# A change to a kernel

A Trainium2 kernel in Tile. Each change is traced through the code before it is run; then its result is given, and at the end why.

## The reference

~~~python
import math
import jax, jax.numpy as jnp
from jax import lax
import numpy as np
D_MODEL = 1024
BATCH = 1
SEQ = 1024
DEPTH = 1
S5_WIDTH = D_MODEL // 2
S5_GROUP = 16
S5_GROUPS = S5_WIDTH // S5_GROUP
S5_STATE = 64
ATTN_HEADS = 8
HEAD_DIM = 64
ATTN_WIDTH = ATTN_HEADS * HEAD_DIM
Q_BLOCK = 128
FFN_HIDDEN = int(math.ceil(8 * D_MODEL / 3 / 256)) * 256
N_ADA = 6
RMS_EPS = 1e-6
IN_SIZES = (S5_WIDTH, ATTN_WIDTH, ATTN_WIDTH, ATTN_WIDTH, D_MODEL, D_MODEL)
IN_SPLITS = tuple(int(s) for s in np.cumsum(IN_SIZES)[:-1])
IN_WIDTH = int(sum(IN_SIZES))
kernel_name = "hybrid_s5_stickbreaking_adaln_block"
def rmsnorm(x, g):
    xf = x.astype(jnp.float32)
    xf = xf * lax.rsqrt(jnp.mean(xf * xf, axis=-1, keepdims=True) + RMS_EPS)
    return (xf * g.astype(jnp.float32)).astype(x.dtype)
def modulate(h, shift, scale):
    return h * (1.0 + scale) + shift
def _linear_recurrence(e1, e2):
    a1, b1 = e1
    a2, b2 = e2
    return a2 * a1, a2 * b1 + b2
def s5_branch(u, lam_re, lam_im, log_dt, b_re, b_im, c_re, c_im, d_skip, w_glu, b_glu):
    bsz, seq, _ = u.shape
    uf = u.astype(jnp.float32).reshape(bsz, seq, S5_GROUPS, S5_GROUP)
    lam = lax.complex(lam_re.astype(jnp.float32), lam_im.astype(jnp.float32))
    dt = jnp.exp(log_dt.astype(jnp.float32))[:, None]
    lam_bar = jnp.exp(lam * dt)
    b = lax.complex(b_re.astype(jnp.float32), b_im.astype(jnp.float32))
    b_bar = ((lam_bar - 1.0) / lam)[..., None] * b
    bu = jnp.einsum('btgi,gpi->btgp', uf.astype(jnp.complex64), b_bar)
    a = jnp.broadcast_to(lam_bar, bu.shape)
    _, states = lax.associative_scan(_linear_recurrence, (a, bu), axis=1)
    cmat = lax.complex(c_re.astype(jnp.float32), c_im.astype(jnp.float32))
    y = jnp.einsum('btgp,gip->btgi', states, cmat).real + d_skip.astype(jnp.float32) * uf
    y = jax.nn.gelu(y.reshape(bsz, seq, S5_WIDTH))
    y = y * jax.nn.sigmoid(y @ w_glu.astype(jnp.float32) + b_glu.astype(jnp.float32))
    return y.astype(u.dtype)
def stick_breaking_attention(q, k, v):
    bsz, seq, _ = q.shape
    n_blocks = seq // Q_BLOCK
    scale = 1.0 / math.sqrt(HEAD_DIM)
    qh = q.astype(jnp.float32).reshape(bsz, n_blocks, Q_BLOCK, ATTN_HEADS, HEAD_DIM)
    qh = qh.transpose(1, 0, 3, 2, 4)
    kh = k.astype(jnp.float32).reshape(bsz, seq, ATTN_HEADS, HEAD_DIM).transpose(0, 2, 1, 3)
    vh = v.astype(jnp.float32).reshape(bsz, seq, ATTN_HEADS, HEAD_DIM).transpose(0, 2, 1, 3)
    starts = jnp.arange(n_blocks, dtype=jnp.int32) * Q_BLOCK
    key_pos = jnp.arange(seq, dtype=jnp.int32)[None, :]
    def one_block(args):
        qb, t0 = args
        z = jnp.einsum('bhqd,bhkd->bhqk', qb, kh) * scale
        q_pos = t0 + jnp.arange(Q_BLOCK, dtype=jnp.int32)[:, None]
        mask = key_pos < q_pos
        log_not = jnp.where(mask, jax.nn.log_sigmoid(-z), 0.0)
        suffix = lax.cumsum(log_not, axis=3, reverse=True) - log_not
        weights = jnp.where(mask, jnp.exp(jax.nn.log_sigmoid(z) + suffix), 0.0)
        return jnp.einsum('bhqk,bhkd->bhqd', weights, vh)
    out = lax.map(one_block, (qh, starts))
    out = out.transpose(1, 0, 3, 2, 4).reshape(bsz, seq, ATTN_WIDTH)
    return out.astype(q.dtype)
def setup_inputs(seed: int = 0) -> dict:
    key = jax.random.key(seed)
    ks = jax.random.split(key, 26)
    f32 = jnp.float32
    D, L, G, P, GS = D_MODEL, DEPTH, S5_GROUPS, S5_STATE, S5_GROUP
    def nrm(k, shape, s):
        return jax.random.normal(k, shape, f32) * s
    return {
        "x": nrm(ks[0], (BATCH, SEQ, D), 1.0),
        "c": nrm(ks[1], (BATCH, D), 1.0),
        "w_ada": nrm(ks[2], (L, D, N_ADA * D), 0.1 * D ** -0.5),
        "b_ada": nrm(ks[3], (L, N_ADA * D), 0.1),
        "norm1_g": 1.0 + nrm(ks[4], (L, D), 0.01),
        "w_in": nrm(ks[5], (L, D, IN_WIDTH), D ** -0.5),
        "lam_re": -0.5 + nrm(ks[6], (L, G, P), 0.01),
        "lam_im": jnp.pi * jnp.arange(P, dtype=f32)[None, None, :] + nrm(ks[7], (L, G, P), 0.01),
        "log_dt": jax.random.uniform(ks[8], (L, G), f32, math.log(1e-3), math.log(1e-1)),
        "b_re": nrm(ks[9], (L, G, P, GS), (2.0 * GS) ** -0.5),
        "b_im": nrm(ks[10], (L, G, P, GS), (2.0 * GS) ** -0.5),
        "c_re": nrm(ks[11], (L, G, GS, P), (2.0 * P) ** -0.5),
        "c_im": nrm(ks[12], (L, G, GS, P), (2.0 * P) ** -0.5),
        "d_skip": nrm(ks[13], (L, G, GS), 1.0),
        "w_glu": nrm(ks[14], (L, S5_WIDTH, S5_WIDTH), S5_WIDTH ** -0.5),
        "b_glu": nrm(ks[15], (L, S5_WIDTH), 0.02),
        "w_a": nrm(ks[16], (L, S5_WIDTH, D), S5_WIDTH ** -0.5),
        "w_b": nrm(ks[17], (L, ATTN_WIDTH, D), ATTN_WIDTH ** -0.5),
        "w_o": nrm(ks[18], (L, D, D), D ** -0.5),
        "norm2_g": 1.0 + nrm(ks[19], (L, D), 0.01),
        "w_ffn_gate": nrm(ks[20], (L, D, FFN_HIDDEN), D ** -0.5),
        "w_ffn_up": nrm(ks[21], (L, D, FFN_HIDDEN), D ** -0.5),
        "w_ffn_down": nrm(ks[22], (L, FFN_HIDDEN, D), FFN_HIDDEN ** -0.5),
        "norm_f_g": 1.0 + nrm(ks[23], (D,), 0.01),
    }
def reference(x, c, w_ada, b_ada, norm1_g, w_in, lam_re, lam_im, log_dt, b_re, b_im, c_re, c_im,
              d_skip, w_glu, b_glu, w_a, w_b, w_o, norm2_g, w_ffn_gate, w_ffn_up, w_ffn_down, norm_f_g):
    cond = jax.nn.silu(c)
    for l in range(DEPTH):
        mod = (cond @ w_ada[l] + b_ada[l])[:, None, :]
        sh1, sc1, g1, sh2, sc2, g2 = jnp.split(mod, N_ADA, axis=-1)
        h = modulate(rmsnorm(x, norm1_g[l]), sh1, sc1)
        proj = h @ w_in[l]
        u, q, k, v, gate_a, gate_b = jnp.split(proj, IN_SPLITS, axis=-1)
        y_a = s5_branch(u, lam_re[l], lam_im[l], log_dt[l], b_re[l], b_im[l], c_re[l], c_im[l],
                        d_skip[l], w_glu[l], b_glu[l]) @ w_a[l]
        y_b = stick_breaking_attention(q, k, v) @ w_b[l]
        merged = (jax.nn.sigmoid(gate_a) * y_a + jax.nn.sigmoid(gate_b) * y_b) @ w_o[l]
        x = x + g1 * merged
        h = modulate(rmsnorm(x, norm2_g[l]), sh2, sc2)
        ffn = (jax.nn.silu(h @ w_ffn_gate[l]) * (h @ w_ffn_up[l])) @ w_ffn_down[l]
        x = x + g2 * ffn
    return rmsnorm(x, norm_f_g)
_drawn_inputs = setup_inputs
def setup_inputs(seed=0):
    import zlib
    import numpy as np
    out = dict(_drawn_inputs(seed))
    spreads = {}
    factors = {'norm1_g': 8.0,
     'lam_re': 64.0,
     'lam_im': 64.0,
     'log_dt': 64.0,
     'b_re': 64.0,
     'b_im': 64.0,
     'c_re': 64.0,
     'c_im': 64.0,
     'd_skip': 2.8,
     'w_glu': 8.0,
     'b_glu': 64.0,
     'norm2_g': 32.291,
     'norm_f_g': 32.829}
    for name, (base, spread) in spreads.items():
        noise = np.random.default_rng([zlib.crc32(name.encode()), seed]).standard_normal(out[name].shape)
        drawn = base * np.exp(spread * noise) if base else spread * noise
        out[name] = __import__('jax').numpy.asarray(drawn.astype(out[name].dtype))
    for name, factor in factors.items():
        out[name] = (out[name] * factor).astype(out[name].dtype)
    return out
~~~

## The kernel

This version passes the check below. Parts that the changes do not touch are left out, as marked.

~~~python
import math
from contextlib import ExitStack
import concourse.bass as bass
import concourse.tile as tile
from concourse import mybir
from concourse._compat import with_exitstack
from concourse.masks import make_identity
F32 = mybir.dt.float32
F32R = mybir.dt.float32r
I32 = mybir.dt.int32
AF = mybir.ActivationFunctionType
ALU = mybir.AluOpType
PSUM = bass.MemoryType.PSUM
# ... lines 14 to 22 left out
class S5:
    def __init__(self, tc, pool, work, psum, ident, lam_reT, lam_imT, log_dtT, b_re, b_im, c_re, c_im, d_skip):
        self.tc, self.nc = tc, tc.nc
        self.pool, self.work, self.psum, self.ident = pool, work, psum, ident
# ... lines 27 to 60 left out
        nc, pool, work = self.nc, self.pool, self.work
# ... lines 62 to 67 left out
        dt, ar, th, n, r = (tmp() for _ in range(5))
# ... lines 69 to 95 left out
        s2 = an
        self.wr = wr = pool.tile([128, 16, 8], F32, name="wr")
# ... lines 98 to 101 left out
        s2, cn, sn = s2[:, :, 0], wr[:, :, 0], wi[:, :, 0]
# ... lines 103 to 159 left out
        self.C = pool.tile([128, 32, 16], F32, name="C")
# ... lines 161 to 172 left out
        ps = self.psum.tile([128, 512], F32, name="s5a")
# ... lines 174 to 176 left out
        nc, pool, work = self.nc, self.pool, self.work
        v, gp = nc.vector, nc.gpsimd
# ... lines 179 to 181 left out
        tn = work.tile([128, 4, 128], F32, name="tn", bufs=2)
# ... lines 183 to 244 left out
    def run(self, m, tabs, u_src, y_dst):
        nc, work = self.nc, self.work
        v = nc.vector
        tc_, tn, inj, o, tz = tabs
# ... lines 249 to 252 left out
        ps = []
# ... lines 254 to 262 left out
        gr = self.scr([4, 128])
# ... lines 264 to 275 left out
        h = work.tile([128, 4, 2, 128], F32, name="h")
        nc.gpsimd.memset(h[:, :, :, 0:1], 0.0)
        a, b = slice(0, 127), slice(1, 128)
        gp = nc.gpsimd.tensor_tensor
        tt(m1[:, :, a], gr[:, :, a], tc_[:, :, a], ALU.mult)
        tt(m2[:, :, a], gi[:, :, a], tn[:, :, a], ALU.mult)
        m3 = self.scr([4, 128])
        m4 = self.scr([4, 128])
        gp(m3[:, :, a], gi[:, :, a], tc_[:, :, a], ALU.mult)
        gp(m4[:, :, a], gr[:, :, a], tn[:, :, a], ALU.mult)
        for g in range(2):
            q = slice(64 * g, 64 * g + 64)
            tt(h[0:64, :, g, b], m1[q, :, a], m2[q, :, a], ALU.subtract)
            tt(h[64:128, :, g, b], m3[q, :, a], m4[q, :, a], ALU.add)
        y = work.tile([128, 8, 128], F32, name="y")
        for hf in range(2):
            p = self.psum.tile([128, 512], F32, name="s5a")
# ... lines 293 to 299 left out
        for j in range(8):
            eng = nc.sync if j % 2 else nc.scalar
            eng.dma_start(out=y_dst.rearrange("(g i) j c -> j i g c", i=16)[j], in_=y[16 * j:16 * j + 16])
P = 128
KT = 8
MASKED = -1.0e30
PRODUCTS = ((0, 0), (0, 1), (1, 0))
class Block:
    def __init__(self, tc, ins, out):
        self.tc, self.nc = tc, tc.nc
        self.i, self.out = ins, out
        self.turn = 0
    def pool(self, name, bufs=1, space=None, side="left"):
# ... lines 313 to 327 stand in the diff
        (lo_eng or nc.vector).tensor_tensor(l, st, h.bitcast(F32), ALU.subtract)
        return h, l
    def rstd(self, pool, ss, n):
        nc = self.nc
        v = pool.tile([P, n], F32, name="rv")
# ... lines 333 to 339 stand in the diff
            nc.vector.tensor_tensor(a, a, v, ALU.mult)
# ... lines 341 to 346 stand in the diff
        make_identity(nc, self.ident)
        self.identr = const.tile([P, P], F32R, name="identr")
        nc.vector.tensor_copy(self.identr, self.ident)
        mask = const.tile([P, P], F32, name="mask")
# ... lines 351 to 353 left out
        self.maskr = const.tile([P, P], F32R, name="maskr")
        nc.vector.tensor_copy(self.maskr, mask)
        self.ones = const.tile([P, 1], F32, name="ones")
        nc.vector.memset(self.ones, 1.0)
        rows = const.tile([P, P], F32, name="rows")
        ld = const.tile([16, 2], F32, name="ld")
# ... lines 360 to 364 left out
        for a, n, k in ((48, "norm1_g", 8), (56, "norm2_g", 8), (64, "b_ada", 48), (112, "b_glu", 4)):
            nc.scalar.dma_start(out=rows[a:a + k], in_=i[n].rearrange("o (k p) -> (o k) p", p=P))
        self.cols = const.tile([P, P], F32, name="cols")
        ps = self.mm.tile([P, 512], F32, name="mm")
        nc.tensor.transpose(ps[:, 0:P], rows, self.ident)
        nc.vector.tensor_copy(self.cols, ps[:, 0:P])
# ... lines 371 to 421 stand in the diff
        n = kts * 3
        j = 0
        for k in range(kts):
            for a, b in PRODUCTS:
                self.nc.tensor.matmul(ps, lhsT=w[a][:, k], rhs=act[h][:, b, k], start=(j == 0), stop=(j == n - 1))
# ... lines 427 to 445 stand in the diff
            for t in range(KT):
                ps = self.mm.tile([P, 512], F32, name="mm")
                j = 0
                for k in range(KT):
                    for a, b in PRODUCTS:
                        nc.tensor.matmul(ps[:, 0:256], lhsT=self.hT[t // 4][:, a, k, P * (t % 4):P * (t % 4) + P],
# ... lines 452 to 480 stand in the diff
            s = slice(512 * h, 512 * h + 512)
# ... lines 482 to 488 stand in the diff
            s = slice(512 * h, 512 * h + 512)
            for t, a, b in ((k[0], A, B), (k[1], B, A)):
                nc.scalar.copy(t[a, 0, s], ps[a])
                nc.vector.tensor_tensor(t[a, 1, s], ps[a], t[a, 0, s].bitcast(F32), ALU.subtract)
                nc.sync.dma_start(out=t[b, :, s].bitcast(F32), in_=t[a, :, s].bitcast(F32))
        return q, k
    def scores(self, q, k, i, work):
        nc = self.nc
        n = P * (i + 1)
# ... lines 498 to 521 stand in the diff
                ps = self.wtp.tile([P, 2, 2, P], F32, name="wtp")
                last = kb + 2 == nk
                for d in range(2):
                    for j in range(2):
                        if last and d == 1 and j == 0:
                            continue
                        nc.tensor.transpose(ps[:, d, j], w[j][:, P * (kb + d):P * (kb + d) + P], self.ident)
                h = wt.tile([P, 2, 2, P], F32R, name="wth")
                l = wt.tile([P, 2, 2, P], F32R, name="wtl")
                if last:
                    nc.gpsimd.memset(h[:, 1, 0].bitcast(F32), 0.0)
                    nc.gpsimd.memset(l[:, 1, 0].bitcast(F32), 0.0)
                    parts = [(0, slice(0, 2)), (1, slice(1, 2))]
                else:
                    parts = [(slice(0, 2), slice(0, 2))]
                for d, j in parts:
                    nc.scalar.copy(h[:, d, j], ps[:, d, j])
# ... lines 539 to 545 stand in the diff
            nc.vector.tensor_tensor(o, av[0:64], o, ALU.add)
            nc.sync.dma_start(out=self.oD[64 * hd:64 * hd + 64, 256 * I:256 * I + 256], in_=o)
    def ada_rest(self, ap):
        nc, i = self.nc, self.i
        w_v = i["w_ada"].rearrange("o (p k) n -> (o p) k n", k=KT)
        for n in (4, 5, 6, 7, 8, 9, 10, 11):
# ... lines 552 to 580 stand in the diff
        y2p = pg.tile([P, 2, 4, 1024], F32R, name="pg")
        src = i["w_glu"][0].rearrange("(k p) n -> p k n", p=P)
        for c in range(2):
            w = self.w3(self.weight(src[:, :, 256 * c:256 * c + 256]), 256)
            for m in (2 * c, 2 * c + 1):
                wm = [t[:, :, P * (m % 2):P * (m % 2) + P] for t in w]
                for h in range(2):
                    s = slice(512 * h, 512 * h + 512)
# ... lines 589 to 595 stand in the diff
        for m in range(4):
            for h in range(2):
                s = slice(512 * h, 512 * h + 512)
# ... lines 599 to 605 stand in the diff
            for m in (2 * c, 2 * c + 1):
                for h in range(2):
                    s = slice(512 * h, 512 * h + 512)
                    g = []
# ... lines 610 to 616 stand in the diff
                        g.append(gt)
                    nc.vector.tensor_tensor(g[0], g[0], g[1], ALU.add)
                    self.split(mg[h][:, 0, m], mg[h][:, 1, m], g[0])
        return mg
    def attend_out(self, mg, x1, const, tp, pp, tpp):
# ... lines 622 to 626 left out
        ps = tpp.tile([P, 512], F32, name="tq")
        nc.tensor.transpose(ps[:, 0:16], rows, self.ident[0:16, 0:16])
        mod = const.tile([P, 16], F32, name="mod2")
        nc.vector.tensor_copy(mod, ps[:, 0:16])
        G = const.tile([P, KT], F32, name="G2")
        nc.vector.scalar_tensor_tensor(G, mod[:, 8:16], 1.0, self.cols[:, 56:64], ALU.add, ALU.mult)
        x_v = i["x"].rearrange("o (t p) d -> p (o t) d", p=P)
        src = i["w_o"][0].rearrange("(k p) n -> p k n", p=P)
        h2 = []
        for c in range(2):
            cs = slice(512 * c, 512 * c + 512)
            ws = [self.w3(self.weight(src[:, 2 * a:2 * a + 2, cs]), 512) for a in range(4)]
            for t in range(KT):
                xt = tp.tile([P, 512], F32, name="xt")
# ... lines 641 to 643 left out
                for k in range(KT):
                    for a, b in PRODUCTS:
                        nc.tensor.matmul(ps, lhsT=mg[t // 4][:, a, k, P * (t % 4):P * (t % 4) + P], rhs=ws[k // 2][b][:, k % 2],
                                         start=(j == 0), stop=(j == 23))
                        j += 1
                xs = x1[:, t, cs]
                nc.vector.tensor_tensor(xs, ps, g1[:, cs], ALU.mult)
                nc.gpsimd.tensor_tensor(xs, xs, xt, ALU.add)
# ... lines 652 to 658 stand in the diff
                nc.scalar.activation(xh[:, t % 2], x1[:, t], AF.Square, accum_out=ss)
                r = self.rstd(const, ss, 1)
                nc.vector.tensor_scalar(xh[:, t % 2], x1[:, t], r, None, ALU.mult)
# ... lines 662 to 677 left out
    def ffn(self, h2, x1, const, hp, tp, gp, dp):
# ... lines 679 to 686 left out
        def gate_up(ch):
            hid = hp.tile([P, 2, 2, 1024], F32R, name="hid")
            for j in range(2):
# ... lines 690 to 692 left out
                b = self.w3(self.weight(wu[:, :, ms]))
                for h in range(2):
                    s = slice(512 * h, 512 * h + 512)
                    pg = gp.tile([P, 512], F32, name="gu")
                    self.project(pg, a, h, h2)
# ... lines 698 to 704 stand in the diff
        def down(ch, hid):
            ws = [self.weight(wd[2 * ch + j], scale=g2) for j in range(2)]
            for t in range(KT):
                ts = slice(P * t, P * t + P)
                for c in range(2):
                    cs = slice(512 * c, 512 * c + 512)
                    ps = dp.tile([P, 512], F32, name="dn")
                    n = 0
                    for j in range(2):
                        for a, b in PRODUCTS:
                            nc.tensor.matmul(ps, lhsT=hid[:, a, j, ts], rhs=ws[j][b][:, cs], start=(n == 0), stop=(n == 5))
# ... lines 716 to 721 stand in the diff
                    r = self.rstd(const, ss, 1)
                    nc.vector.scalar_tensor_tensor(o, x1[:, t], r, gf, ALU.mult, ALU.mult)
# ... lines 724 to 731 left out
    def run(self):
        tc, nc, i = self.tc, self.nc, self.i
        with ExitStack() as es:
            dram = es.enter_context(tc.tile_pool(name="dram", bufs=1, space=bass.MemoryType.DRAM))
            self.uD = dram.tile([512, 8, P], F32, name="uD")
# ... lines 737 to 792 stand in the diff
                dp = s4.enter_context(self.pool("dn", 4, PSUM))
                self.ffn(h2, x1, const, hp, tp, gup, dp)
def hybrid_block(tc, args, out):
    Block(tc, args, out).run()
_INS = ["x", "c", "w_ada", "b_ada", "norm1_g", "w_in", "lam_re", "lam_im", "log_dt", "b_re", "b_im", "c_re", "c_im",
        "d_skip", "w_glu", "b_glu", "w_a", "w_b", "w_o", "norm2_g", "w_ffn_gate", "w_ffn_up", "w_ffn_down", "norm_f_g"]
_OUTS = [((1, 1024, 1024), "float32")]
def kernel(**inputs):
# ... lines 801 to 807 left out
    for name in _INS:
        a = _np.ascontiguousarray(inputs[name])
        arrays[f"in_{name}_dram"] = a
        args[name] = nc.dram_tensor(f"in_{name}_dram", a.shape, _mybir.dt.from_np(a.dtype), kind="ExternalInput").ap()
    outs = []
    for k, (shape, dtype) in enumerate(_OUTS):
        dt = _mybir.dt.from_np(_np.dtype(dtype))
        outs.append(nc.dram_tensor(f"out_{k}_dram", shape, dt, kind="ExternalOutput").ap())
    with _tile.TileContext(nc) as tc:
        hybrid_block(tc, args, outs[0])
    r = _run(nc, [arrays], core_ids=[0])
    got = tuple(r.results[0][f"out_{k}_dram"] for k in range(len(_OUTS)))
    return got[0]
~~~

## The check

Each version is built for the chip and then run in the instruction-level simulator with its race detector on. The run must end, and the outputs must be finite and agree with the reference within bounds. A version can fail by a data race, a semaphore race, a deadlock, NaN or inf, wrong values, a read of memory that it has not written, or a refusal by the build. The simulator fills memory that was never written with NaN and refuses most reads of bytes that still belong to an earlier tile. Tile gives a tile its slot at its first write; tiles of one tag take their slots in the order in which the code first writes them, while other ready work may be reordered; a deadlock over slots is found when the kernel is built.

## Change 1, to the kernel above

~~~diff
--- before.py
+++ after.py
@@ -313,15 +313,17 @@
         if space is None:
             return self.tc.tile_pool(name=name, bufs=bufs, side=side)
         return self.tc.tile_pool(name=name, bufs=bufs, space=space)
-    def weight(self, src, scale=None, lo_eng=None):
+    def weight(self, src, scale=None, lo_eng=None, first=None):
         nc = self.nc
-        st = self.wp.tile([P, 1024], F32, name="ws")
+        st = self.wp.tile([P, 1024], F32, name="ws", bufs=2)
         k = self.turn % len(self.wring)
         self.turn += 1
         pool, tag = self.wring[k]
         h = pool.tile([P, 1024], F32R, name=tag + "h")
         l = pool.tile([P, 1024], F32R, name=tag + "l")
-        nc.sync.dma_start(out=st.rearrange("p (a b) -> p a b", b=src.shape[-1]) if len(src.shape) == 3 else st, in_=src)
+        ld = nc.sync.dma_start(out=st.rearrange("p (a b) -> p a b", b=src.shape[-1]) if len(src.shape) == 3 else st, in_=src)
+        if first is not None:
+            self.after(ld, first)
         if scale is not None:
             nc.gpsimd.tensor_tensor(st, st, scale, ALU.mult)
         nc.scalar.copy(h, st)
@@ -333,7 +335,7 @@
         y = pool.tile([P, n], F32, name="ry")
         a = pool.tile([P, n], F32, name="ra")
         nc.vector.tensor_scalar(v, ss, 1.0 / 1024.0, 1e-6, ALU.mult, ALU.add)
-        nc.scalar.activation(y, v, AF.Ln)
+        self.after(nc.scalar.activation(y, v, AF.Ln), self.fence)
         nc.scalar.activation(y, y, AF.Exp, scale=-0.5)
         for _ in range(2):
             nc.vector.tensor_tensor(a, y, y, ALU.mult)
@@ -341,6 +343,14 @@
             nc.vector.tensor_scalar(a, a, -0.5, 1.5, ALU.mult, ALU.add)
             nc.vector.tensor_tensor(y, y, a, ALU.mult)
         return y
+    def after(self, ins, first):
+        self.tc.add_manual_dep(ins.ins, first.ins.name, mybir.DependencyInfo(mybir.DependencyClass.NoSync, mybir.DependencyReason.DATA),
+                               reason="order")
+    def exp_ln(self, first=None):
+        ins = self.tc.keep_in_program_order(self.nc.scalar.preload_act_table_set("natural_log_exp_and_others"))
+        if first is not None:
+            self.after(ins, first)
+        self.fence = ins
     def consts(self, const):
         nc, i = self.nc, self.i
         self.ident = const.tile([P, P], F32, name="ident")
@@ -371,51 +381,62 @@
         self.cond = const.tile([P, KT], F32, name="cond")
         nc.scalar.dma_start(out=self.cond, in_=i["c"].rearrange("o (p k) -> (o p) k", k=KT))
         nc.scalar.activation(self.cond, self.cond, AF.Silu)
-    def start(self, const):
+        self.exp_ln()
+    def start(self, const, up):
         nc, i = self.nc, self.i
-        x = self.C.tile([P, KT, 1024], F32, name="big")
         ss = const.tile([P, KT], F32, name="ss1")
         x_v = i["x"].rearrange("o (t p) d -> p (o t) d", p=P)
+        w_v = i["w_ada"].rearrange("o (p k) (s n) -> (o p) k s n", k=KT, n=1024)
+        self.hT = [self.PA.tile([P, 2, KT, 512], F32R, name="pa"), self.PB.tile([P, 2, KT, 512], F32R, name="pb")]
         with self.pool("s0", 1, side="right") as sp, self.pool("s0a", 2, side="right") as ap, \
-                self.pool("s0p", 1, PSUM) as pp, self.pool("s0t", 2, PSUM) as tp:
+                self.pool("s0p", 1, PSUM) as pp, self.pool("s0t", 1, PSUM) as tp, self.pool("s0m", 4, PSUM) as mp:
+            x = sp.tile([P, KT, 1024], F32, name="x")
             xT = sp.tile([P, KT, 1024], F32, name="xT")
             for t in range(KT):
                 nc.sync.dma_start(out=x[:, t], in_=x_v[:, t])
-                nc.scalar.activation(xT[:, t], x[:, t], AF.Square, accum_out=ss[:, t:t + 1])
-            r = self.rstd(const, ss, KT)
-            w_v = i["w_ada"].rearrange("o (p k) n -> (o p) k n", k=KT)
-            ps = pp.tile([P, 16], F32, name="adap")
-            for n in range(4):
-                w = ap.tile([P, KT, 512], F32, name="wa")
-                n2 = (n + 2) % 4
-                nc.sync.dma_start(out=w, in_=w_v[:, :, 512 * n2:512 * n2 + 512])
-                for q in range(4):
-                    for k in range(KT):
-                        nc.tensor.matmul(ps[:, 4 * n2 + q:4 * n2 + q + 1], lhsT=w[:, k, P * q:P * q + P], rhs=self.cond[:, k:k + 1],
-                                         start=(k == 0), stop=(k == KT - 1))
-            for t in range(KT):
-                nc.vector.tensor_scalar(x[:, t], x[:, t], r[:, t:t + 1], None, ALU.mult)
+            ps = pp.tile([P, 2, KT], F32, name="adap")
+            mod = const.tile([P, 2, KT], F32, name="mod1")
+            G = const.tile([P, KT], F32, name="G1")
+            ws = []
             for h in range(2):
+                t4 = slice(4 * h, 4 * h + 4)
+                for t in range(4 * h, 4 * h + 4):
+                    nc.scalar.activation(xT[:, t], x[:, t], AF.Square, accum_out=ss[:, t:t + 1])
+                r = self.rstd(const, ss[:, t4], 4)
+                for t in range(4):
+                    xt = x[:, 4 * h + t]
+                    if t % 2:
+                        nc.gpsimd.tensor_scalar(xt, xt, r[:, t:t + 1], None, ALU.mult)
+                    else:
+                        nc.vector.tensor_scalar(xt, xt, r[:, t:t + 1], None, ALU.mult)
                 for k in range(KT):
-                    t4 = tp.tile([P, 512], F32, name="tp")
+                    q = tp.tile([P, 512], F32, name="tp")
                     for t in range(4):
-                        nc.tensor.transpose(t4[:, P * t:P * t + P], x[:, 4 * h + t, P * k:P * k + P], self.ident)
-                    eng = nc.scalar.copy if k % 2 else nc.vector.tensor_copy
-                    eng(xT[:, k, 512 * h:512 * h + 512], t4)
-            mod = const.tile([P, 16], F32, name="mod1")
-            nc.vector.tensor_tensor(mod, ps, self.cols[:, 64:80], ALU.add)
-            G = const.tile([P, KT], F32, name="G1")
-            nc.vector.scalar_tensor_tensor(G, mod[:, 8:16], 1.0, self.cols[:, 48:56], ALU.add, ALU.mult)
-            self.hT = []
-            for h in range(2):
-                t = self.AB.tile([P, 2, KT, 512], F32R, name="ab")
-                self.hT.append(t)
-                for k in range(KT):
+                        nc.tensor.transpose(q[:, P * t:P * t + P], x[:, 4 * h + t, P * k:P * k + P], self.ident)
+                    nc.scalar.copy(xT[:, k, 512 * h:512 * h + 512], q)
+            for k in range(KT):
+                w = ap.tile([P, KT, 2, P], F32, name="wa")
+                for q in range(2):
+                    nc.sync.dma_start(out=w[:, :, q], in_=w_v[:, :, q, P * k:P * k + P])
+                if k < 3:
+                    ws.append(self.u_weight(k))
+                acc = ap.tile([P, 2, P], F32, name="acc")
+                nc.vector.tensor_scalar(acc, w[:, 0], self.cond[:, 0:1], None, ALU.mult)
+                for j in range(1, KT):
+                    nc.vector.scalar_tensor_tensor(acc, w[:, j], self.cond[:, j:j + 1], acc, ALU.mult, ALU.add)
+                for q in range(2):
+                    nc.tensor.matmul(ps[:, q, k:k + 1], lhsT=acc[:, q], rhs=self.ones, start=True, stop=True)
+                b = self.cols[:, 64:80].rearrange("p (q k) -> p q k", q=2)
+                nc.vector.tensor_tensor(mod[:, :, k], ps[:, :, k], b[:, :, k], ALU.add)
+                nc.vector.scalar_tensor_tensor(G[:, k:k + 1], mod[:, 1, k:k + 1], 1.0, self.cols[:, 48 + k:49 + k], ALU.add, ALU.mult)
+                for h in range(2):
+                    t = self.hT[h]
                     xk = xT[:, k, 512 * h:512 * h + 512]
-                    nc.scalar.activation(t[:, 0, k], xk, AF.Identity, bias=mod[:, k:k + 1], scale=G[:, k:k + 1])
-                    nc.vector.tensor_scalar(xk, xk, G[:, k:k + 1], mod[:, k:k + 1], ALU.mult, ALU.add)
-                    eng = nc.gpsimd if k % 4 == 3 else nc.vector
-                    eng.tensor_tensor(t[:, 1, k], xk, t[:, 0, k].bitcast(F32), ALU.subtract)
+                    nc.scalar.activation(t[:, 0, k], xk, AF.Identity, bias=mod[:, 0, k:k + 1], scale=G[:, k:k + 1])
+                    nc.vector.tensor_scalar(xk, xk, G[:, k:k + 1], mod[:, 0, k:k + 1], ALU.mult, ALU.add)
+                    (nc.gpsimd if h else nc.vector).tensor_tensor(t[:, 1, k], xk, t[:, 0, k].bitcast(F32), ALU.subtract)
+            for m in range(4):
+                self.u_proj(m, ws[m] if m < 3 else self.u_weight(m), [self.mm, mp, mp, self.mm][m], up)
     def in_cols(self, c0):
         return self.i["w_in"][0].rearrange("(k p) n -> p k n", p=P)[:, :, c0:c0 + P]
     def project(self, ps, w, h, act, kts=KT):
@@ -427,19 +448,18 @@
                 j += 1
     def w3(self, w, n=P):
         return [t.rearrange("p (k n) -> p k n", n=n) for t in w]
-    def u_proj(self, sp):
+    def u_weight(self, m):
+        return self.w3(self.weight(self.in_cols(P * m)))
+    def u_proj(self, m, w, pp, sp):
         nc = self.nc
-        for m in range(4):
-            w = self.w3(self.weight(self.in_cols(P * m)))
-            us = sp.tile([P, 8, P], F32, name="us")
-            for h in range(2):
-                ps = self.mm.tile([P, 512], F32, name="mm")
-                self.project(ps, w, h, self.hT)
-                nc.scalar.copy(us[:, :, 64 * h:64 * h + 64], ps.rearrange("p (c j) -> p j c", j=8))
-            nc.sync.dma_start(out=self.uD[P * m:P * m + P], in_=us)
-    def v_proj(self):
+        us = sp.tile([P, 8, P], F32, name="us")
+        for h in range(2):
+            ps = pp.tile([P, 512], F32, name="mm")
+            self.project(ps, w, h, self.hT)
+            nc.scalar.copy(us[:, :, 64 * h:64 * h + 64], ps.rearrange("p (c j) -> p j c", j=8))
+        nc.sync.dma_start(out=self.uD[P * m:P * m + P], in_=us)
+    def v_proj(self, vp):
         nc = self.nc
-        self.V = self.C.tile([P, KT, 8, P], F32R, name="big")
         src = self.i["w_in"][0].rearrange("(k p) n -> p k n", p=P)
         for c in range(2):
             ws = [self.w3(self.weight(src[:, 4 * a:4 * a + 4, 1536 + 256 * c:1792 + 256 * c]), 256) for a in range(2)]
@@ -452,29 +472,28 @@
                                          rhs=ws[k // 4][b][:, k % 4], start=(j == 0), stop=(j == 23))
                         j += 1
                 pv = ps[:, 0:256].rearrange("p (h d) -> p h d", d=64)
-                hv = self.V[:, t, 4 * c:4 * c + 4, 0:64]
-                nc.scalar.copy(hv, pv)
-                nc.vector.tensor_tensor(self.V[:, t, 4 * c:4 * c + 4, 64:128], pv, hv.bitcast(F32), ALU.subtract)
-    def gates(self, gp):
+                v = vp.tile([P, 4, P], F32R, name="vst")
+                nc.scalar.copy(v[:, :, 0:64], pv)
+                nc.vector.tensor_tensor(v[:, :, 64:128], pv, v[:, :, 0:64].bitcast(F32), ALU.subtract)
+                nc.sync.dma_start(out=self.vD[P * t:P * t + P, 4 * c:4 * c + 4], in_=v.bitcast(F32))
+    def gate(self, g, m, gp, first=None):
         nc = self.nc
-        for g in range(2):
-            for m in range(KT):
-                w = self.w3(self.weight(self.in_cols(2048 + 1024 * g + P * m)))
-                for h in range(2):
-                    ps = self.mm.tile([P, 512], F32, name="mm")
-                    self.project(ps, w, h, self.hT)
-                    st = gp.tile([P, 512], F32, name="gst")
-                    if (2 * m + h) % 2:
-                        nc.vector.tensor_copy(st, ps)
-                    else:
-                        nc.scalar.copy(st, ps)
-                    nc.sync.dma_start(out=self.gD[g, P * m:P * m + P, 512 * h:512 * h + 512], in_=st)
-    def qk_proj(self, hp, qp, kp):
+        w = self.w3(self.weight(self.in_cols(2048 + 1024 * g + P * m), first=first))
+        for h in range(2):
+            ps = self.mm.tile([P, 512], F32, name="mm")
+            self.project(ps, w, h, self.hT)
+            st = gp.tile([P, 512], F32, name="gst")
+            if (2 * m + h) % 2:
+                nc.vector.tensor_copy(st, ps)
+            else:
+                nc.scalar.copy(st, ps)
+            nc.sync.dma_start(out=self.gD[g, P * m:P * m + P, 512 * h:512 * h + 512], in_=st)
+    def qk_proj(self, hp, qp, kp, first):
         nc = self.nc
         q = [qp.tile([P, 1024], F32R, name="q") for _ in range(2)]
         k = [kp.tile([P, 2, 1024], F32R, name="k") for _ in range(2)]
         A, B = slice(0, 64), slice(64, 128)
-        wq = self.w3(self.weight(self.in_cols(512 + P * hp)))
+        wq = self.w3(self.weight(self.in_cols(512 + P * hp), first=first))
         for h in range(2):
             ps = self.mm.tile([P, 512], F32, name="mm")
             self.project(ps, wq, h, self.hT)
@@ -482,7 +501,7 @@
             for t, a, b in ((q[0], A, B), (q[1], B, A)):
                 nc.scalar.activation(t[a, s], ps[a], AF.Copy, scale=0.125)
                 nc.vector.scalar_tensor_tensor(t[b, s], ps[a], 0.125, t[a, s].bitcast(F32), ALU.mult, ALU.subtract)
-        wk = self.w3(self.weight(self.in_cols(1024 + P * hp)))
+        wk = self.w3(self.weight(self.in_cols(1024 + P * hp), first=first))
         for h in range(2):
             ps = self.mm.tile([P, 512], F32, name="mm")
             self.project(ps, wk, h, self.hT)
@@ -498,24 +517,27 @@
         z = self.zp.tile([P, 1024], F32, name="z")
         for c in range(0, n, 512):
             e = min(c + 512, n)
-            nc.tensor.matmul(z[:, c:e], lhsT=q[:, P * i:P * i + P], rhs=k[:, 0, c:e], start=True, stop=False)
+            self.z_mm = nc.tensor.matmul(z[:, c:e], lhsT=q[:, P * i:P * i + P], rhs=k[:, 0, c:e], start=True, stop=False)
             nc.tensor.matmul(z[:, c:e], lhsT=q[:, P * i:P * i + P], rhs=k[:, 1, c:e], start=False, stop=(e < n))
         nc.tensor.matmul(z[:, n - P:n], lhsT=self.identr, rhs=self.maskr, start=False, stop=True)
         z = z[:, 0:n]
         a = work.tile([P, 1024], F32, name="wa")[:, 0:n]
-        r = work.tile([P, 1024], F32, name="wr")[:, 0:n]
+        r = work.tile([P, 1024], F32, name="wr", bufs=3)[:, 0:n]
         nc.scalar.activation(a, z, AF.Abs)
         nc.scalar.activation(a, a, AF.Exp, scale=-1.0)
         nc.scalar.activation(a, a, AF.Ln, bias=1.0)
         nc.vector.tensor_scalar(r, z, 0.0, None, ALU.max)
         nc.vector.tensor_tensor_scan(r[:, ::-1], a[:, ::-1], r[:, ::-1], 0.0, ALU.add, ALU.add)
         nc.vector.tensor_tensor(r, z, r, ALU.subtract)
-        nc.scalar.activation(r, r, AF.Exp)
+        self.last_exp = nc.scalar.activation(r, r, AF.Exp)
         return r
-    def head(self, hd, q, k, work, wt, op):
+    def head(self, hd, q, k, V, work, wt, op):
         nc = self.nc
         for I in range(4):
-            w = [self.scores(q, k, 2 * I + j, work) for j in range(2)]
+            w = []
+            for j in range(2):
+                w.append(self.scores(q, k, 2 * I + j, work))
+                self.marks.append(self.z_mm)
             av = self.avp.tile([P, 512], F32, name="av")[:, 0:256]
             nk = 2 * I + 2
             for kb in range(0, nk, 2):
@@ -539,7 +561,7 @@
                     nc.vector.tensor_tensor(l[:, d, j], ps[:, d, j], h[:, d, j].bitcast(F32), ALU.subtract)
                 for d in range(2):
                     for t, x in enumerate((h, l)):
-                        nc.tensor.matmul(av, lhsT=self.V[:, kb + d, hd], rhs=x[:, d].rearrange("p j q -> p (j q)"),
+                        nc.tensor.matmul(av, lhsT=V[:, kb + d, hd % 2], rhs=x[:, d].rearrange("p j q -> p (j q)"),
                                          start=(kb + d == 0 and t == 0), stop=(kb + d == nk - 1 and t == 1))
             o = op.tile([64, 256], F32, name="o")
             nc.scalar.copy(o, av[64:128])
@@ -552,29 +574,37 @@
             acc = ap.tile([P, 512], F32, name="acc", bufs=1)
             for k in range(KT):
                 w = ap.tile([P, 512], F32, name="aw", bufs=2)
-                nc.sync.dma_start(out=w, in_=w_v[:, k, 512 * n:512 * n + 512])
+                nc.gpsimd.dma_start(out=w, in_=w_v[:, k, 512 * n:512 * n + 512])
                 if k == 0:
                     nc.gpsimd.tensor_scalar(acc, w, self.cond[:, k:k + 1], None, ALU.mult)
                 else:
                     nc.gpsimd.tensor_scalar(w, w, self.cond[:, k:k + 1], None, ALU.mult)
                     nc.gpsimd.tensor_tensor(acc, acc, w, ALU.add)
-            ps = self.mm.tile([P, 512], F32, name="mm")
-            nc.tensor.matmul(ps[0:1], lhsT=self.ones, rhs=acc, start=True, stop=True)
-            row = ap.tile([1, 512], F32, name="arow", bufs=1)
-            nc.scalar.dma_start(out=row, in_=i["b_ada"][:, 512 * n:512 * n + 512])
-            nc.vector.tensor_tensor(row, ps[0:1], row, ALU.add)
-            nc.sync.dma_start(out=self.mD[:, 512 * (n - 4):512 * (n - 4) + 512], in_=row)
+            nc.gpsimd.dma_start(out=self.aD[:, n - 4], in_=acc)
+    def ada_rows(self, yp, tp, pa):
+        nc = self.nc
+        for n in range(0, 8, 2):
+            t = yp.tile([P, 8, P], F32, name="raw").rearrange("p a b -> p (a b)")
+            nc.sync.dma_start(out=t.rearrange("p (a b) -> p a b", a=2), in_=self.aD[:, n:n + 2])
+            for j in range(2):
+                c = 512 * (n + j)
+                row = tp.tile([P, 512], F32, name="sg")[0:1]
+                nc.sync.dma_start(out=row, in_=self.i["b_ada"][:, 2048 + c:2560 + c])
+                ps = pa.tile([P, 512], F32, name="pa")
+                nc.tensor.matmul(ps[0:1], lhsT=self.ones, rhs=t[:, 512 * j:512 * j + 512], start=True, stop=True)
+                nc.vector.tensor_tensor(row, ps[0:1], row, ALU.add)
+                nc.sync.dma_start(out=self.mD[:, c:c + 512], in_=row)
     def split(self, hi, lo, src, eng=None):
         self.nc.scalar.copy(hi, src)
         (eng or self.nc.vector).tensor_tensor(lo, src, hi.bitcast(F32), ALU.subtract)
-    def merge(self, pg, tp, pa):
+    def merge(self, yp_, pg, tp, pa):
         nc, i = self.nc, self.i
-        big = self.AB.tile([P, 2, 4, 1024], F32, name="ab")
-        raw, y = big[:, 0], big[:, 1]
+        y = yp_.tile([P, 4, 1024], F32, name="y")
+        yp = pg.tile([P, 2, 4, 1024], F32R, name="pg")
         for m in range(4):
-            nc.sync.dma_start(out=raw[:, m], in_=self.yD[P * m:P * m + P].rearrange("p j c -> p (j c)"))
-            nc.scalar.activation(y[:, m], raw[:, m].rearrange("p (j c) -> p c j", j=8), AF.Gelu_apprx_tanh)
-        yp = pg.tile([P, 2, 4, 1024], F32R, name="pg")
+            raw = yp_.tile([P, 8, P], F32, name="raw")
+            nc.sync.dma_start(out=raw, in_=self.yD[P * m:P * m + P])
+            self.after(nc.scalar.activation(y[:, m], raw.rearrange("p j c -> p c j"), AF.Gelu_apprx_tanh), self.last_exp)
         for m in range(4):
             self.split(yp[:, 0, m], yp[:, 1, m], y[:, m])
         halves = lambda t: [t[:, :, :, 0:512], t[:, :, :, 512:1024]]
@@ -589,7 +619,7 @@
                     ps = pa.tile([P, 512], F32, name="pa")
                     self.project(ps, wm, h, halves(yp), 4)
                     sg = tp.tile([P, 512], F32, name="sg")
-                    nc.scalar.activation(sg, ps, AF.Sigmoid, bias=self.cols[:, 112 + m:113 + m])
+                    sig = nc.scalar.activation(sg, ps, AF.Sigmoid, bias=self.cols[:, 112 + m:113 + m])
                     nc.vector.tensor_tensor(sg, y[:, m, s], sg, ALU.mult)
                     self.split(y2p[:, 0, m, s], y2p[:, 1, m, s], sg)
         op = pg.tile([P, 2, 4, 1024], F32R, name="pg")
@@ -599,7 +629,7 @@
                 o = tp.tile([P, 512], F32, name="sg")
                 nc.sync.dma_start(out=o, in_=self.oD[P * m:P * m + P, s])
                 self.split(op[:, 0, m, s], op[:, 1, m, s], o)
-        mg = [self.AB.tile([P, 2, KT, 512], F32R, name="ab"), self.C.tile([P, 2, KT, 512], F32R, name="big")]
+        mg = [self.PA.tile([P, 2, KT, 512], F32R, name="pa"), self.PB.tile([P, 2, KT, 512], F32R, name="pb")]
         srcs = [i[n][0].rearrange("(k p) n -> p k n", p=P) for n in ("w_a", "w_b")]
         for c in range(4):
             ws = [self.w3(self.weight(s[:, :, 256 * c:256 * c + 256]), 256) for s in srcs]
@@ -610,7 +640,7 @@
                     for b in range(2):
                         gt = tp.tile([P, 512], F32, name=f"g{b}")
                         nc.sync.dma_start(out=gt, in_=self.gD[b, P * m:P * m + P, s])
-                        nc.scalar.activation(gt, gt, AF.Sigmoid)
+                        self.after(nc.scalar.activation(gt, gt, AF.Sigmoid), sig)
                         ps = pa.tile([P, 512], F32, name="pa")
                         self.project(ps, [t[:, :, P * (m % 2):P * (m % 2) + P] for t in ws[b]], h, halves((y2p, op)[b]), 4)
                         nc.vector.tensor_tensor(gt, ps, gt, ALU.mult)
@@ -652,7 +682,7 @@
                 if c == 0:
                     continue
                 if t % 4 == 0:
-                    h2.append(self.AB.tile([P, 2, KT, 512], F32R, name="ab"))
+                    h2.append((self.PC, self.PA)[t // 4].tile([P, 2, KT, 512], F32R, name="pa"))
                 if t % 2 == 0:
                     xh = tp.tile([P, 2, 1024], F32, name="xh", bufs=1)
                 ss = const.tile([P, 1], F32, name="ss2", bufs=2)
@@ -698,7 +728,7 @@
                     pu = gp.tile([P, 512], F32, name="gu")
                     self.project(pu, b, h, h2)
                     t = tp.tile([P, 512], F32, name="ft")
-                    nc.scalar.activation(t, pg, AF.Silu)
+                    self.silu = nc.scalar.activation(t, pg, AF.Silu)
                     nc.vector.tensor_tensor(t, pu, t, ALU.mult)
                     self.split(hid[:, 0, j, s], hid[:, 1, j, s], t)
             return hid
@@ -716,6 +746,8 @@
                             n += 1
                     nc.vector.tensor_tensor(x1[:, t, cs], ps, x1[:, t, cs], ALU.add)
                 if ch == NC - 1:
+                    if t == 0:
+                        self.exp_ln(self.silu)
                     o = tp.tile([P, 1024], F32, name="oo")
                     ss = const.tile([P, 1], F32, name="ss3", bufs=2)
                     nc.scalar.activation(o, x1[:, t], AF.Square, accum_out=ss)
@@ -737,56 +769,69 @@
             self.yD = dram.tile([512, 8, P], F32, name="yD")
             self.oD = dram.tile([512, 1024], F32, name="oD")
             self.gD = dram.tile([2, 1024, 1024], F32, name="gD")
+            self.vD = dram.tile([1024, 8, P], F32, name="vD")
+            self.aD = dram.tile([P, 8, 512], F32, name="aD")
             self.mD = dram.tile([1, 4096], F32, name="mD")
             const = es.enter_context(self.pool("const"))
-            self.AB = es.enter_context(self.pool("ab", 2))
-            self.wp = es.enter_context(self.pool("w", 2))
+            self.wp = es.enter_context(self.pool("w", 4))
             self.wring = [(self.wp, "w")]
-            cs = ExitStack()
-            self.C = cs.enter_context(self.pool("c"))
+            self.PA = es.enter_context(self.pool("pa"))
+            pb = ExitStack()
+            self.PB = pb.enter_context(self.pool("pb"))
             with ExitStack() as s1:
                 self.mm = s1.enter_context(self.pool("mm", 2, PSUM))
                 self.consts(const)
-                self.start(const)
                 gp = s1.enter_context(self.pool("g", 2, side="right"))
-                with self.pool("s5", 1, side="right") as pool, self.pool("s5w", 1, side="right") as work, \
-                        self.pool("us", 1, side="right") as up, self.pool("s5p", 2, PSUM) as psum:
-                    s5 = S5(tc, pool, work, psum, self.ident, self.cols[:, 16:32], self.cols[:, 32:48], self.cols[:, 0:16],
-                            *(i[n] for n in ("b_re", "b_im", "c_re", "c_im", "d_skip")))
-                    self.u_proj(up)
-                    for m in range(4):
-                        s5.run(m, s5.tables(m), self.uD[P * m:P * m + P], self.yD[P * m:P * m + P])
-                    self.v_proj()
+                with self.pool("us", 2, side="right") as up:
+                    self.start(const, up)
+                    with self.pool("s5", 1, side="right") as pool, self.pool("s5w", 1, side="right") as work, \
+                            self.pool("vs", 2, side="right") as vp, self.pool("s5p", 2, PSUM) as psum:
+                        s5 = S5(tc, pool, work, psum, self.ident, self.cols[:, 16:32], self.cols[:, 32:48], self.cols[:, 0:16],
+                                *(i[n] for n in ("b_re", "b_im", "c_re", "c_im", "d_skip")))
+                        for m in range(4):
+                            s5.run(m, s5.tables(m), self.uD[P * m:P * m + P], self.yD[P * m:P * m + P])
+                        self.v_proj(vp)
+                        for m in range(KT):
+                            self.gate(0, m, gp)
                 with ExitStack() as s2:
                     qp = s2.enter_context(self.pool("q", 3, side="right"))
                     kp = s2.enter_context(self.pool("k", 3, side="right"))
+                    vp = s2.enter_context(self.pool("v", 2, side="right"))
                     work = s2.enter_context(self.pool("work", 2, side="right"))
-                    wt = s2.enter_context(self.pool("wt", 3, side="right"))
+                    wt = s2.enter_context(self.pool("wt", 2, side="right"))
                     op = s2.enter_context(self.pool("o", 2, side="right"))
+                    ap = s2.enter_context(self.pool("ar", 1, side="right"))
                     self.zp = s2.enter_context(self.pool("zp", 2, PSUM))
                     self.wtp = s2.enter_context(self.pool("wtp", 1, PSUM))
                     self.avp = s2.enter_context(self.pool("avp", 1, PSUM))
+                    self.ada_rest(ap)
+                    self.marks = []
                     for hp in range(4):
-                        q, k = self.qk_proj(hp, qp, kp)
+                        V = vp.tile([P, KT, 2, P], F32R, name="V")
+                        nc.sync.dma_start(out=V.bitcast(F32), in_=self.vD.rearrange("(t p) h d -> p t h d", p=P)[:, :, 2 * hp:2 * hp + 2])
+                        q, k = self.qk_proj(hp, qp, kp, self.marks[-8] if hp else None)
                         for a in range(2):
-                            self.head(2 * hp + a, q[a], k[a], work, wt, op)
-                    self.gates(gp)
+                            self.head(2 * hp + a, q[a], k[a], V, work, wt, op)
+                    for m in range(KT):
+                        self.gate(1, m, gp, self.marks[8 * m])
             with ExitStack() as s3:
+                yp = s3.enter_context(self.pool("y", 1, side="right"))
                 pg = s3.enter_context(self.pool("pg", 2, side="right"))
                 tp = s3.enter_context(self.pool("mt", 2, side="right"))
-                self.mm = s3.enter_context(self.pool("mm3", 2, PSUM))
-                pa = s3.enter_context(self.pool("pa", 6, PSUM))
-                self.ada_rest(tp)
-                mg = self.merge(pg, tp, pa)
+                pa = s3.enter_context(self.pool("pa", 8, PSUM))
+                mg = self.merge(yp, pg, tp, pa)
+                self.ada_rows(yp, tp, pa)
             with ExitStack() as s4:
                 xp = s4.enter_context(self.pool("x1", 1, side="right"))
                 x1 = xp.tile([P, KT, 1024], F32, name="x1")
-                wx = s4.enter_context(self.pool("wx", 3, side="right"))
-                self.wring = [(self.wp, "w"), (wx, "wx"), (wx, "wx"), (self.wp, "w"), (wx, "wx")]
+                self.PC = s4.enter_context(self.pool("pc", 1, side="right"))
+                wx = s4.enter_context(self.pool("wx", 1, side="right"))
+                self.wring = [(self.wp, "w")] * 4 + [(wx, "wx")]
                 self.turn = 0
+                self.exp_ln()
                 with self.pool("ot", 2, side="right") as tp, self.pool("wop", 4, PSUM) as pp, self.pool("tq", 2, PSUM) as tpp:
                     h2 = self.attend_out(mg, x1, const, tp, pp, tpp)
-                cs.close()
+                pb.close()
                 hp = s4.enter_context(self.pool("hid", 2))
                 tp = s4.enter_context(self.pool("ft", 2, side="right"))
                 gup = s4.enter_context(self.pool("gu", 4, PSUM))
~~~

### Trace

1. The hunks in order.
- `weight`: staging tag "ws" gets `bufs=2` in a pool now of 4; new `first` adds a NoSync edge on the load.
- `rstd`: the Ln is ordered after `self.fence`. New `after` and `exp_ln`; `consts` ends with `exp_ln()`.
- `start`: x and xT in "s0"; hT in PA/PB; ada by vector accumulate plus a ones matmul; PSUM pools s0p 1, s0t 1, s0m 4, mm 2; `u_weight`/`u_proj` called inside.
- `v_proj` writes DRAM vD; `gate` is one (g, m); `qk_proj` takes `first`.
- `scores`/`head` record `z_mm` and `last_exp`; "wr" gets 3 slots; V is per head pair.
- `ada_rest` on gpsimd DMA into aD; `ada_rows` reads it; `merge` uses the new pool "y".
- h2 from PC/PA; silu fence; `run` rearranged.

2. PSUM banks. Start: mm 2 + s0p 1 + s0t 1 + s0m 4 = 8. S5 stage: mm 2 + s5p 2 of tag "s5a" = 4 (other tags lie in omitted lines, and that pool is unchanged). Attention: mm 2, zp 2 tiles of 4 KiB = 4 banks, wtp 1, avp 1 = 8. Merge: pa 8. attend_out: wop 4 + tq 2 = 6. ffn: gu 4 + dn 4 = 8. Each fits.

3. SBUF in start, per partition in KiB. PA 2·8·512·4 = 32, PB 32. w: ws 2·4 = 8, wh 4·4 = 16, wl 16, so 40. const holds ident, identr, mask, maskr, rows and cols at 0.5 each, plus small padded tiles; roughly 5. Right side: g 2·2 = 4, us 2·4 = 8, s0 64, s0a: wa 8·2·128·4 = 8 twice = 16, acc 1 twice = 2. Sum 32+32+40+5+4+8+64+18 = 203 against about 208. That is close, so in bytes: 32768·2 + 40960 + 4096 + 8192 + 65536 + 18432 = 202752. About 212,800 bytes are usable, leaving about 10,000 for const. Const: ident, identr, mask, maskr, rows, cols = 3072; ones, ld, cond, ss1, ps-free mod1, G1, rv, ry, ra and a few later small tiles (mod2, G2, ss2, ss3), under 2.5 KiB. Wide `g1`, `g2`, `gf` tiles lie in omitted lines of attend_out and ffn. If those three are [P,1024] F32 in const, 12 KiB would be added; whether they are is not printed, and const is open throughout. The before version had ab 2·32 = 64, w 2·(4·3) = 24, big 32, then s0 32, s0a 32, g 4 (g opened after start): 184 before const. Attention stage then needs its own total.

4. Attention total: PA 32 + PB 32 + w 40 = 104. Right: g 4, q 3·4 = 12, k 3·8 = 24, v 2·(8·2·128·4 = 8) = 16, work: wa 2·4 + wr 3·4 = 20, wt: wth and wtl 2 KiB each, 2 slots = 8, o 2·1 = 2, ar: acc 2 + aw 4 = 6. Sum 104 + 92 = 196, leaving 12 less const. attend_out: PA, PB, w 104, x1 32, PC 32, wx wxh+wxl 8, ot: xt 2·2 = 4, xh 8, sum 188 plus omitted tags. Merge: 104 + y (16 + raw 4) 20 + pg 2·32 = 64 + mt: sg, g0, g1 two each of 2 KiB = 12: 200. ffn: pb closed, so 72 + hid 2·16 = 32 + x1 32 + PC 32 + wx 8 = 176 + ft (ft 2·2, oo 2·4) = 188. The tightest is start at 198 KiB, with 10 left. Sizes were clearly chosen near the limit; g2 and gf can be in pools of ffn, unseen. This stays unresolved at the wide tiles.

5. Is pool order legal? PB is the last left pool opened and `pb.close()` comes before hid opens left; wp and PA remain beneath. On the right, gp opens in s1 before us, s0 above us closes first, then s5, s5w, vs. "g" and "us" nest. s4: x1, pc, wx, ot nest. Stack order holds.

6. Tile lifetime: PA has one slot. hT[0] is PA's tile, last read by gate(1,7). mg[0] takes PA in merge after that; mg[1] takes PB. In attend_out h2[0] takes PC and h2[1] takes PA. Does h2[1] release mg[0] in time? h2[1] is first written at c=1, t≥4; mg[t//4] for t≥4 is mg[1], so mg[0]'s last reader is the c=1, t=3 matmuls, earlier in code. No cycle. PB closes after mg[1]'s readers.

7. Wring in s4: `[(wp,"w")]*4 + [(wx,"wx")]`, five turns. attend_out holds `ws` of 4 weights live at once, turns 0-3 on wp's 4 slots; c=1 uses turn 4 (wx), then wp 0-2. In code order four are needed at once at most; for c=1 these are wx 1 and wp 3. ws staging has 2 and is freed by copy/subtract. ffn holds a and b, then two down weights; in code order it needs at most four, rolling. Fine. In start, `u_weight(k)` for k<3 is made before m=3's: four live, 4 slots. v_proj holds two, merge two.

8. Start's u_proj: `[self.mm, mp, mp, self.mm][m]` with tag "mm": m=1 and 2 use mp's 4 slots, two each; m=0 and 3 use mm. `us` has 2 slots, released by the DMA. The mp pool closes after start; Tile orders the reuse.

9. The psum `ps` [P,2,KT] takes start=True per column on one bank, each a single matmul. A later start clears bits, not data, as the Trainium skill's PSUM page states, so columns 0..k-1 survive. `mod[:, :, k]` reads [P,2] against `ps[:, :, k]`, shapes equal. The matmul lhsT `acc[:, q]` [128 k-part, 128], rhs ones [128,1] gives out[n] = sum over p of acc[p,n]: the row p*8+j of w_ada is `(o p) k`, and cond uses `(p k)`, matching. Column s·1024 + 128k + n: shift at q=0, scale at q=1; cols 64:80 has shift in 64..71, scale 72..79. G uses cols 48+k. Right. `tensor_scalar(acc, w[:, 0], ...)`: [P,2,P] on both sides.

10. The w DMA: `w[:, :, q]` is [P,8,128] and the source `w_v[:, :, q, P*k:P*k+P]` is [P,8,128]. Balanced at three dims.

11. xT serves first as Square scratch then as transpose destination. For h=0: Square writes xT[:,0..3] and then the transposed copies write xT[:, k, 0:512] for k=0..7. For h=1: Square writes xT[:, 4..7] whole rows! That includes xT[:, 4..7, 0:512], which the h=0 copies have already filled with transposed x. `nc.scalar.activation(xT[:, t], x[:, t], AF.Square, accum_out=...)` for t=4..7 is traced after those copies, so Tile orders it as a later write.

12. Does anything rewrite xT[:, 4..7, 0:512] before use? In h=1 the copies go to `xT[:, k, 512 * h:512 * h + 512]`, columns 512:1024 only. Then `xk = xT[:, k, 512 * h:...]` for k=4..7, h=0 reads columns 0:512: these hold x² of token tile k instead of the transposed normalised x. In the before version all Squares preceded all copies, so scratch use was harmless. Could Tile reorder the Square before the copy? It tracks WAW in trace order, so the copy comes first and the Square second. Values are finite, and wrong for tokens 0..511 on features 512..1023.

13. Remaining places. `ss[:, t4]` slices: the accumulation is per column, rstd n=4, r[:, t] for t in 0..3, right. `rstd` tiles in const with one slot: the second call reuses rv, ry and ra; r of h=0 is read by the scalings traced before it. `nc.gpsimd.tensor_scalar` works SBUF to SBUF. V: vD [1024,8,128] written at rows P*t, heads 4c..4c+3, read back with `2*hp:2*hp+2`, used as `hd % 2`: consistent. Marks: eight per head, 64 in all; `marks[8*m]` reaches 56, and `marks[-8]` exists after head 1. aD is [P,8,512], each slot filled before `ada_rows`. mD column c = 512n matches b_ada 2048+c. `ada_rows` precedes attend_out's reads.

14. Weighing. Certain on every schedule: step 12's overwrite puts squared inputs, finite and untransposed, into a quarter of hT, in u, q, k, v and both gates. Comparison happens at the end. A build refusal over SBUF space (step 4) is possible through unprinted tiles. No NaN source follows: the squares are modest values. Forecast: the kernel builds and runs, and the output disagrees with the reference over the first half of the tokens, and later ones through the scan and attention.

Verdict before the run: it gives wrong values (chance of passing: 4 in 100).

### Result

The version gave wrong values.

~~~text
output 0 (1, 1024, 1024): relative error 8.396e-01 (under 2e-2 is asked for); farthest at (0, 479, 903): -279.6684875488281 for 129.14230346679688
~~~

## Trying a fix

Steps 11 and 12 found it: the relative error of 8.396e-01 follows from the second half's squares left in `xT`, and token 479 lies inside the damaged range. A repair needs scratch that holds no live data; plane 0 of `hT[h]` is still unused then.

~~~diff
--- before.py
+++ after.py
@@ -402,5 +402,7 @@
                 t4 = slice(4 * h, 4 * h + 4)
                 for t in range(4 * h, 4 * h + 4):
-                    nc.scalar.activation(xT[:, t], x[:, t], AF.Square, accum_out=ss[:, t:t + 1])
+                    u = 2 * (t % 4)
+                    sq = self.hT[h][:, 0, u:u + 2].rearrange("p a b -> p (a b)").bitcast(F32)
+                    nc.scalar.activation(sq, x[:, t], AF.Square, accum_out=ss[:, t:t + 1])
                 r = self.rstd(const, ss[:, t4], 4)
                 for t in range(4):
~~~

Each square now fills two rows of 512 in plane 0 of `hT[h]`, 1024 contiguous words; the Identity activations later rewrite all eight rows before `project` reads them. `xT` no longer receives squares. No tile is added, so space totals stand. The F32 view of an F32R tile matches `V.bitcast(F32)`, though a refusal of the view is a small risk, as is a second wrong value that the large error hid. Chance of passing: 88 in 100.

The patched version was refused by the build.

~~~text
DOES NOT COMPILE: [INTERNAL_ERROR] [NCC_INLA001] Unhandled exception with message: === BIR verification failed ===
Reason: Instruction output is consumed by FP32r matmult I-487 but is not rounded to FP32r
Instruction: I-151
Opcode: Activation
Instruction Source: (Activation: I-151)Source Kernel "kernel:"File "kernel.py",line 406
Output index: 0
Argument AP:
Access Pattern: [[8192,128],[1,1024]]
Offset: 0
Memory Location: {pa_121}@SB<0,61088>(128x32768)#Internal DebugInfo: <pa_121||[128, 2, 8, 512]>
[cut]
~~~

### A second try, on top of the first

The run shows that the first try's cause stands untested and that its patch fell short at the build. The cut message names Activation I-151, 1024 words at offset 0 of `pa_121`, whose output is consumed by FP32r matmult I-487 but not rounded to FP32r. That fits the patched Square: `.bitcast(F32)` made it write plain F32 into plane 0 of a `hT` tile, which `project` feeds to matmuls. The build refuses that writer although the Identity activations overwrite it later. A repair needs 1024 F32 words that no matmul reads and that hold nothing yet. The "us" slots have exactly that size: `u_proj` first fills them after the loops, and only by a copy and a DMA. A further tile in "s0" would eat the narrow SBUF margin.

~~~diff
--- before.py
+++ after.py
@@ -402,6 +402,5 @@
                 t4 = slice(4 * h, 4 * h + 4)
                 for t in range(4 * h, 4 * h + 4):
-                    u = 2 * (t % 4)
-                    sq = self.hT[h][:, 0, u:u + 2].rearrange("p a b -> p (a b)").bitcast(F32)
+                    sq = up.tile([P, 8, P], F32, name="us").rearrange("p a b -> p (a b)")
                     nc.scalar.activation(sq, x[:, t], AF.Square, accum_out=ss[:, t:t + 1])
                 r = self.rstd(const, ss[:, t4], 4)
~~~

The squares now land in F32 tiles of tag "us" that feed no matmul, so the refusal has no writer left, and `xT` keeps its transposed copies. The tag keeps its two slots of 4 KiB, so no space is added. Each slot frees after its Square, before `u_proj` needs one, so no slot cycle arises. What remains is a tile that is written and never read, and a second value fault not yet seen. Chance of passing: 90 in 100.

The patched version passed the check.

The pass bears out the cause: with the Squares in tag "us", the values agree; the patched version was not run on a chip. The patch cures the fault and keeps the per-half Squares. It gives up separate use of the two "us" slots: scratch must leave them before `u_proj` fills them. The first forecast's "matches `V.bitcast(F32)`" misled: that view is a DMA's output, while the refused writer is an Activation. In the second try, "only by a copy and a DMA" is wrong: the copy fills a "us" tile, and the DMA reads it. Its "needs" is too strict as well: the message objects only to the missing rounding, and a Square that writes F32R into `hT` was not tried. The other hunks were not tested alone.

## Why change 1 failed

Plain program order in the code decides: a buffer may serve as scratch only while it holds no result still to be read, and dependency tracking keeps a later full-row write in its place. Before the change every Square preceded every copy. A chip would be harmed too: copy, Square and the Identity read all sit on ScalarE, whose queue the Trainium skill's PSUM page calls strict FIFO.

The build's refusal adds a rule: an Activation whose output the verifier traces to an FP32r matmul has to write F32R, and a later overwrite in the code did not excuse it.

The trace in hindsight. Steps 11 and 12 decided it, by comparing the second half's full-row Square writes with the half-row copies before and after them. One side claim is false: step 4 calls start, at 198 KiB, the tightest stage, yet its own sum for merge is 200 KiB, which leaves 8 of 208 for const. The verdict did not rest on it.

Steps 3 and 4 left open the tiles `g1`, `g2` and `gf` in omitted lines; the result settles that the build found room. It also settles that no deadlock, the doubt behind steps 6 and 7, and no uninitialised read came first. Step 2 left S5's other PSUM tags to omitted lines. Step 14 named no second fault, and the pass of the patched version shows none that the check catches.

To carry over. When a loop is split into passes, check that no scratch write of a later pass touches bytes that an earlier pass has filled with results still to be read.
